# A change to a kernel

A Trainium2 kernel in Tile for eight cores. Each change is traced through the code before it is run; then its result is given, and at the end why.

## The inputs

From the reference program:

~~~python
D_MODEL = 2048
BATCH = 1
SEQ = 256
DEPTH = 2
BLOCK_Q = 128
RMS_EPS = 1e-6
ROPE_THETA = 10000.0
MASK_VALUE = -1e30
DA_HEADS = 8
DA_QK_DIM = 128
DA_V_DIM = 2 * DA_QK_DIM
DA_WIDTH = DA_HEADS * DA_V_DIM
LAMBDA_STD = 0.1
SB_HEADS = 16
SB_HEAD_DIM = 128
SB_WIDTH = SB_HEADS * SB_HEAD_DIM
SEGMENT_SIZES = (
    2 * DA_HEADS * DA_QK_DIM,
    2 * DA_HEADS * DA_QK_DIM,
    DA_WIDTH,
    DA_WIDTH,
    SB_WIDTH,
    SB_WIDTH,
    SB_WIDTH,
    SB_WIDTH,
    D_MODEL,
    D_MODEL,
)
IN_COLS = sum(SEGMENT_SIZES)
kernel_name = "hybrid_diffattn_stickbreaking_gated"
_drawn_inputs = setup_float32
def setup_float32(seed: int = 0) -> dict:
    key = jax.random.key(0)
    ks = jax.random.split(key, 13)
    f32 = jnp.float32
    x = jax.random.normal(ks[0], (BATCH, SEQ, D_MODEL), f32)
    norm_gain = 1.0 + 0.02 * jax.random.normal(ks[1], (DEPTH, D_MODEL), f32)
    w_in = jax.random.normal(ks[2], (DEPTH, D_MODEL, IN_COLS), f32) * D_MODEL ** -0.5
    qk_q_gain = 1.0 + 0.02 * jax.random.normal(ks[3], (DEPTH, DA_QK_DIM), f32)
    qk_k_gain = 1.0 + 0.02 * jax.random.normal(ks[4], (DEPTH, DA_QK_DIM), f32)
    lambda_q1 = LAMBDA_STD * jax.random.normal(ks[5], (DEPTH, DA_QK_DIM), f32)
    lambda_k1 = LAMBDA_STD * jax.random.normal(ks[6], (DEPTH, DA_QK_DIM), f32)
    lambda_q2 = LAMBDA_STD * jax.random.normal(ks[7], (DEPTH, DA_QK_DIM), f32)
    lambda_k2 = LAMBDA_STD * jax.random.normal(ks[8], (DEPTH, DA_QK_DIM), f32)
    subln_gain = 1.0 + 0.02 * jax.random.normal(ks[9], (DEPTH, DA_V_DIM), f32)
    w_branch_a = jax.random.normal(ks[10], (DEPTH, DA_WIDTH, D_MODEL), f32) * DA_WIDTH ** -0.5
    w_branch_b = jax.random.normal(ks[11], (DEPTH, SB_WIDTH, D_MODEL), f32) * SB_WIDTH ** -0.5
    w_out = jax.random.normal(ks[12], (DEPTH, D_MODEL, D_MODEL), f32) * D_MODEL ** -0.5
    return {"x": x, "norm_gain": norm_gain, "w_in": w_in,
            "qk_q_gain": qk_q_gain, "qk_k_gain": qk_k_gain,
            "lambda_q1": lambda_q1, "lambda_k1": lambda_k1,
            "lambda_q2": lambda_q2, "lambda_k2": lambda_k2,
            "subln_gain": subln_gain, "w_branch_a": w_branch_a,
            "w_branch_b": w_branch_b, "w_out": w_out}
def setup_float32(seed=0):
    import zlib
    import numpy as np
    out = dict(_drawn_inputs(seed))
    spreads = {}
    factors = {'norm_gain': 3.514,
     'qk_q_gain': 8.0,
     'qk_k_gain': 8.0,
     'lambda_k2': 7.793,
     'subln_gain': 8.0}
    for name, (base, spread) in spreads.items():
        noise = np.random.default_rng([zlib.crc32(name.encode()), seed]).standard_normal(out[name].shape)
        drawn = base * np.exp(spread * noise) if base else spread * noise
        out[name] = __import__('jax').numpy.asarray(drawn.astype(out[name].dtype))
    for name, factor in factors.items():
        out[name] = (out[name] * factor).astype(out[name].dtype)
    return out
def setup_inputs():
    return {k: jnp.asarray(v).astype(jnp.bfloat16) for k, v in setup_float32(0).items()}
~~~

## The kernel

This version passes the check below.

~~~python
import math
import ml_dtypes
import numpy as np
import concourse.bass as bass
from concourse import mybir
F32 = mybir.dt.float32
F32R = mybir.dt.float32r
F16 = mybir.dt.float16
BF = mybir.dt.bfloat16
I32 = mybir.dt.int32
AF = mybir.ActivationFunctionType
OP = mybir.AluOpType
AX = mybir.AxisListType
PE, ACT, DVE, POOL, SP = (
    mybir.EngineType.PE,
    mybir.EngineType.Activation,
    mybir.EngineType.DVE,
    mybir.EngineType.Pool,
    mybir.EngineType.SP,
)
EPS = 1e-6
NEG = -1e30
SCALE = 128**-0.5
def input_shard_spec():
    c = ("core_a", "core_b", "hbm")
    return {
        "w_branch_a": (None, None, c),
        "w_branch_b": (None, None, c),
        "w_out": (None, None, c),
    }
def _tables():
    d = 128
    inv = np.exp(-(np.arange(0, d, 2, dtype=np.float32) / d) * np.float32(math.log(10000.0))).astype(np.float32)
    ang = np.arange(256, dtype=np.float32)[:, None] * inv[None, :]
    t = np.stack([np.cos(ang), np.sin(ang)], 1).astype(np.float32)
    return np.ascontiguousarray(t.reshape(2, 128, 2, 64).transpose(1, 0, 2, 3)).astype(np.float32)
def _consts():
    i = np.arange(128)
    ident = np.eye(128, dtype=np.float32)
    causal = np.where(i[None, :] <= i[:, None], 0.0, NEG).astype(np.float32)
    strict_t = np.where(i[:, None] < i[None, :], 0.0, NEG).astype(np.float32)
    tri = np.where(i[:, None] >= i[None, :], -1.0, 0.0).astype(np.float32)
    ones = -np.ones((128, 128), np.float32)
    bf = np.ascontiguousarray(np.stack([ident, causal, strict_t, tri, ones], 1)).astype(ml_dtypes.bfloat16)
    return ident, bf
def kernel(tc, ins, outs):
    nc = tc.nc
    cos_sin = nc.inline_tensor(_tables(), name="rope_tables")
    f32c, bfc = _consts()
    const_np = nc.inline_tensor(f32c, name="const_mats")
    const_bf = nc.inline_tensor(bfc, name="const_bf")
    nc.scalar.preload_act_table_set("natural_log_exp_and_others")
    from contextlib import ExitStack
    with ExitStack() as st:
        one = st.enter_context(tc.tile_pool(name="one", bufs=1))
        wp = st.enter_context(tc.tile_pool(name="wp", bufs=16))
        tp2 = st.enter_context(tc.tile_pool(name="tp2", bufs=6))
        w32p = st.enter_context(tc.tile_pool(name="w32p", bufs=4))
        wk = st.enter_context(tc.tile_pool(name="wk", bufs=1))
        wk2 = st.enter_context(tc.tile_pool(name="wk2", bufs=2))
        sm = st.enter_context(tc.tile_pool(name="sm", bufs=4))
        ps = st.enter_context(tc.tile_pool(name="ps", bufs=1, space=bass.MemoryType.PSUM))
        def ptile(tag, shape=(128, 512), dt=F32, bufs=2):
            return ps.tile(list(shape), dt, tag=tag, name=tag, bufs=bufs)
        hg16 = [one.tile([128, 8, 256], F16, name=f"hg16_{b}") for b in range(2)]
        hg32 = [one.tile([128, 8, 257], F32R, name=f"hg32_{b}") for b in range(2)]
        gua = [one.tile([128, 8, 256], F16, name=f"gua{b}") for b in range(2)]
        gub = [one.tile([128, 8, 256], F16, name=f"gub{b}") for b in range(2)]
        gy = [one.tile([128, 8, 256], F16, name=f"gy{b}") for b in range(2)]
        gx = [t[:].bitcast(BF) for t in gua]
        G = [list(range(8))]
        NS = 4 * 3 + 4 + 2 + 2
        shared = [t[:] for grp in (hg16, hg32, gua, gub, gy) for t in grp]
        cc = st.enter_context(tc.collective(replica_groups=G, shared_outs=shared, sems=NS))
        st.enter_context(tc.manual_schedule(engines={PE, SP, POOL}))
        sems = list(cc.sems)
        def bcast(dst, src):
            s = sems.pop(0)
            inc = cc.remote_dma_broadcast_einops(dst, src, remote_sem=s, repeat="R p f -> S p R f")
            cc.wait_inc(s, inc, acquire=[dst])
        xt = [wp.tile([128, 2048], BF, tag="w", name=f"xt{b}") for b in range(2)]
        ident = one.tile([128, 128], F32, name="ident")
        bmat = one.tile([128, 5, 128], BF, name="bmat")
        nones = one.tile([128, 128], F32, name="nones")
        warm = wk.tile([128, 512], BF, tag="sz", name="warm")
        nc.vector.memset(warm[:], 0.0)
        nc.vector.memset(nones[:], -1.0)
        grow = one.tile([32, 128], BF, name="grow")
        grow2 = one.tile([14, 128], BF, name="grow2")
        cs = one.tile([128, 2, 2, 64], F32, name="cs")
        xo_in = one.tile([128, 2, 256], BF, name="xo_in")
        gains = one.tile([128, 2, 256], BF, name="gains")
        nc.scalar.dma_start(ident[:], const_np[:, :])
        nc.scalar.dma_start(grow[:], ins["norm_gain"].rearrange("l (k p) -> (l k) p", p=128))
        for b, lo, hi in ((0, 0, 256), (0, 256, 1024), (1, 0, 256), (0, 1024, 2048), (1, 256, 2048)):
            nc.sync.dma_start(xt[b][:, lo:hi], ins["x"][0, b * 128 : (b + 1) * 128, lo:hi])
        pid = nc.sync.partition_id()
        def load_gains():
            for i, name in enumerate(("qk_q_gain", "qk_k_gain")):
                nc.sync.dma_start(
                    gains[:, i, :], ins[name].rearrange("l c -> (l c)").unsqueeze(0).to_broadcast([128, 256])
                )
            nc.sync.dma_start(cs[:], cos_sin[:, :, :, :])
        def load_late():
            nc.sync.dma_start(bmat[:], const_bf[:, :, :])
            nc.sync.dma_start(
                grow2[0:2, :], ins["norm_gain"][1, bass.ds(pid * 256, 256)].rearrange("(j p) -> j p", p=128)
            )
            nc.sync.dma_start(grow2[2:6, :], ins["subln_gain"].rearrange("l (j p) -> (l j) p", p=128))
            for i, name in enumerate(("lambda_q1", "lambda_q2", "lambda_k1", "lambda_k2")):
                nc.sync.dma_start(grow2[6 + 2 * i : 8 + 2 * i, :], ins[name][:, :])
            nc.sync.dma_start(
                xo_in[:], ins["x"][0][:, bass.ds(pid * 256, 256)].rearrange("(b p) n -> p b n", p=128)
            )
        def seg_load(l, a, b2, nm, gate):
            tiles = []
            for i in range(4):
                t = wp.tile([128, 4, 512], BF, tag="w", name=f"w{nm}{l}_{i}")
                if gate and i == 0:
                    nc.gpsimd.memset(t[:, 0, 0:2], 0.0)
                for j, s in enumerate((a, b2)):
                    nc.sync.dma_start(
                        t[:, :, j * 256 : (j + 1) * 256],
                        ins["w_in"][l][i * 512 : (i + 1) * 512, bass.ds(pid * 256 + s * 2048, 256)].rearrange(
                            "(k p) n -> p k n", p=128
                        ),
                    )
                tiles.append(t)
            return tiles
        SEG = dict(qk=(0, 1), sqk=(4, 5), v=(2, 6), z=(3, 7), g=(9, 8))
        W = [{}, {}]
        def load(l, nm, gate=False):
            if nm in SEG:
                W[l][nm] = seg_load(l, *SEG[nm], nm, gate)
                return
            W[l][nm] = []
            if nm == "ab":
                for i in range(4):
                    t = wp.tile([128, 2, 4, 256], BF, tag="w", name=f"wab{l}_{i}")
                    for j, n2 in enumerate(("w_branch_b", "w_branch_a")):
                        nc.sync.dma_start(
                            t[:, j], ins[n2][l][i * 512 : (i + 1) * 512, :].rearrange("(k p) n -> p k n", p=128)
                        )
                    W[l][nm].append(t)
            else:
                for i in range(2):
                    t = wp.tile([128, 8, 256], BF, tag="w", name=f"wo{l}_{i}")
                    for j in range(2):
                        nc.sync.dma_start(
                            t[:, j * 4 : (j + 1) * 4],
                            ins["w_out"][l][i * 1024 + j * 512 : i * 1024 + (j + 1) * 512, :].rearrange(
                                "(k p) n -> p k n", p=128
                            ),
                        )
                    W[l][nm].append(t)
        def convert0():
            W[0]["qk32"] = []
            for i in range(4):
                t = w32p.tile([128, 4, 512], F32R, tag="w32", name=f"w32_0_{i}")
                w = W[0]["qk"][i]
                nc.vector.tensor_copy(t[:, 0, :], w[:, 0, :])
                a = nc.scalar.copy(t[:, 1, :], w[:, 1, :])
                for k in (2, 3):
                    nc.gpsimd.tensor_copy(t[:, k, :], w[:, k, :])
                with tc.issue_after(a.ins):
                    prep16(0, i)
                W[0]["qk32"].append(t)
            return a
        def convert1(after_act, after_dve):
            W[1]["qk32"] = []
            for i in range(4):
                t = w32p.tile([128, 4, 512], F32R, tag="w32", name=f"w32_1_{i}")
                w = W[1]["qk"][i]
                with tc.issue_after(after_act.ins), tc.issue_after(after_dve.ins):
                    for k in range(4):
                        if k % 2:
                            nc.scalar.copy(t[:, k, :], w[:, k, :])
                        else:
                            nc.vector.tensor_copy(t[:, k, :], w[:, k, :])
                W[1]["qk32"].append(t)
        id16 = one.tile([128, 128], F16, name="id16")
        idb, mcaus, mstrict, tri, nonesb = (bmat[:, i, :] for i in range(5))
        mean256 = one.tile([128, 128], F32R, name="mean256")
        gT = one.tile([128, 16], F32, name="gT")
        g2T = one.tile([128, 14], F32, name="g2T")
        gown = g2T[:, 0:2]
        growf = tp2.tile([32, 128], F32, tag="t2k", name="growf")
        grow2f = tp2.tile([14, 128], F32, tag="t2k", name="grow2f")
        epst = one.tile([128, 1], F32, name="epst")
        nc.vector.memset(epst[:], EPS)
        xoT = [one.tile([128, 256], F32, name=f"xoT{b}") for b in range(2)]
        NR = {}
        rstd, rp, eprp, ss, diag = {}, {}, {}, {}, {}
        def prep(b):
            ss[b] = sm.tile([128, 2], F32, tag="ss0", name="ss0")
            junk = tp2.tile([128, 256], BF, tag="t2k", name="junk")
            nc.scalar.activation(junk[:, 0:256], xt[b][:, 0:256], AF.Square, accum_out=ss[b][:, 0:1])
            v = sm.tile([128, 1], F32, tag="v0", name="v0")
            nc.vector.tensor_scalar(v[:], ss[b][:, 0:1], 1.0 / 256, EPS, OP.mult, OP.add)
            nc.scalar.activation(v[:], v[:], AF.Ln)
            rs = sm.tile([128, 1], F32, tag="rs0", name="rs0")
            nc.scalar.activation(rs[:], v[:], AF.Exp, scale=-0.5)
            r = one.tile([128, 1], F32, name=f"rp{b}")
            nc.vector.tensor_scalar(r[:].bitcast(I32), rs[:].bitcast(I32), 0x7F800000, None, OP.bitwise_and)
            rp[b] = r
            dg = wk2.tile([128, 128], BF, tag="diag", name="diag")
            nc.vector.tensor_scalar(dg[:], ident[:], r[:], None, OP.mult)
            if b == 0:
                nc.vector.tensor_copy(growf[:], grow[:])
                gps = ptile("pj", bufs=3)
                nc.tensor.transpose(gps[:, 0:32], growf[:], ident[0:32, 0:32])
                nc.vector.tensor_copy(gT[:], gps[:, 0:16])
            diag[b] = dg
        def flip(b, *idx):
            for i in idx:
                tp = ptile("tr")
                for k in range(4):
                    kk = i * 4 + k
                    nc.tensor.matmul(
                        tp[:, k * 128 : (k + 1) * 128], xt[b][:, kk * 128 : (kk + 1) * 128], diag[b][:],
                        start=True, stop=True,
                    )
                if b == 0 and i % 2:
                    for k in range(4):
                        kk = i * 4 + k
                        nc.scalar.activation(
                            hg32[b][:, kk // 2, (kk % 2) * 128 : (kk % 2) * 128 + 128],
                            tp[:, k * 128 : (k + 1) * 128], AF.Copy, scale=gT[:, kk : kk + 1],
                        )
                    continue
                nc.vector.tensor_tensor(
                    hg32[b][:, 2 * i : 2 * i + 2, 0:256].rearrange("p r (j t) -> p r j t", j=2),
                    tp[:].rearrange("p (r j t) -> p r j t", r=2, j=2),
                    gT[:, i * 4 : i * 4 + 4].rearrange("p (r j) -> p r j", r=2).unsqueeze(3)
                    .to_broadcast([128, 2, 2, 128]), OP.mult,
                )
        def prep16(b, *idx):
            for i in idx:
                nc.scalar.copy(hg16[b][:, 2 * i : 2 * i + 2, :], hg32[b][:, 2 * i : 2 * i + 2, 0:256].bitcast(F32))
        def exact(b):
            r = rp[b]
            nc.scalar.activation(junkl[:, 0:1792], xt[b][:, 256:2048], AF.Square, accum_out=ss[b][:, 1:2])
            e = one.tile([128, 1], F32, name=f"eprp{b}")
            nc.vector.tensor_scalar(e[:], r[:], r[:], EPS, OP.mult, OP.mult)
            eprp[b] = e
            sv = sm.tile([128, 1], F32, tag="sv", name="sv")
            nc.vector.tensor_tensor(sv[:], ss[b][:, 0:1], ss[b][:, 1:2], OP.add)
            nc.vector.tensor_scalar(sv[:], sv[:], r[:], r[:], OP.mult, OP.mult)
            nc.vector.tensor_scalar(sv[:], sv[:], 1.0 / 2048, e[:], OP.mult, OP.add)
            nc.scalar.activation(sv[:], sv[:], AF.Ln)
            rd = one.tile([128, 1], F32, name=f"rstd0_{b}")
            nc.scalar.activation(rd[:], sv[:], AF.Exp, scale=-0.5)
            rstd[0, b] = rd
        def rows(l, b):
            n = 2 if l == 0 else 1
            dg = wk2.tile([128, 2, 128], F32, tag="dgr", name="dgr")
            for i, c in enumerate((rstd[l, b], rp[b])[:n]):
                nc.vector.tensor_scalar(dg[:, i], ident[:], c[:], None, OP.mult)
            tp = ptile("tr")
            nc.tensor.matmul(tp[:, 0 : n * 128], nones[:], dg[:, 0:n], start=True, stop=True)
            NR[l, b] = one.tile([128, n, 128], F32, name=f"NR{l}{b}")
            nc.vector.tensor_copy(NR[l, b][:], tp[:, 0 : n * 128].rearrange("p (n t) -> p n t", n=n))
        def late_consts():
            nc.vector.tensor_copy(id16[:], ident[:])
            nc.vector.tensor_scalar(mean256[:], nones[:], -1.0 / 256, None, OP.mult)
            nc.vector.tensor_copy(grow2f[:], grow2[:])
            gps = ptile("ov", bufs=1)
            nc.tensor.transpose(gps[:, 0:14], grow2f[:], ident[0:14, 0:14])
            nc.vector.tensor_copy(g2T[:], gps[:, 0:14])
            lp = sm.tile([128, 4], F32, tag="lp", name="lp", bufs=1)
            nc.vector.tensor_tensor(lp[:], g2T[:, 6:10], g2T[:, 10:14], OP.mult)
            return gps, lp
        def late_consts2(gps, lp):
            nc.tensor.matmul(gps[:, 16:20], nones[:], lp[:], start=True, stop=True)
            le = sm.tile([128, 4], F32, tag="le", name="le", bufs=1)
            nc.scalar.activation(le[:], gps[:, 16:20], AF.Exp, scale=-1.0)
            for l in range(2):
                li = 0.8 - 0.6 * math.exp(-0.3 * l)
                nlam[l] = one.tile([128, 1], F32, name=f"nlam{l}")
                nc.vector.tensor_tensor(nlam[l][:], le[:, 2 + l : 3 + l], le[:, l : l + 1], OP.subtract)
                nc.vector.tensor_scalar(nlam[l][:], nlam[l][:], li, None, OP.subtract)
                nsg[l] = one.tile([128, 2], F32, name=f"nsg{l}")
                nc.vector.tensor_scalar(nsg[l][:], g2T[:, 2 + 2 * l : 4 + 2 * l], li - 1.0, None, OP.mult)
        def own_x():
            for b in range(2):
                tp = ptile("tr")
                for j in range(2):
                    nc.tensor.matmul(
                        tp[:, j * 128 : (j + 1) * 128], xo_in[:, b, j * 128 : (j + 1) * 128], idb, start=True, stop=True
                    )
                nc.vector.tensor_copy(xoT[b][:], tp[:, 0:256])
        CT, ST, nsg, nlam = {}, {}, {}, {}
        def tables(l):
            gf = sm.tile([128, 2, 128], F32, tag="gf", name="gf", bufs=1)
            nc.gpsimd.tensor_scalar(gf[:, 0], gains[:, 0, l * 128 : (l + 1) * 128], SCALE, None, OP.mult)
            nc.gpsimd.tensor_copy(gf[:, 1], gains[:, 1, l * 128 : (l + 1) * 128])
            gfn = sm.tile([128, 2, 64], F32, tag="gfn", name="gfn", bufs=1)
            nc.gpsimd.tensor_scalar(gfn[:], gf[:, :, 64:128], -1.0, None, OP.mult)
            for b in range(2):
                CT[l, b] = one.tile([128, 2, 128], F32, name=f"CT{l}{b}")
                ST[l, b] = one.tile([128, 2, 128], F32, name=f"ST{l}{b}")
                for i in range(2):
                    nc.gpsimd.tensor_tensor(
                        CT[l, b][:, i, :].rearrange("p (h d) -> p h d", h=2), gf[:, i].rearrange("p (h d) -> p h d", h=2),
                        cs[:, b, 0:1, :].to_broadcast([128, 2, 64]), OP.mult,
                    )
                    nc.gpsimd.tensor_tensor(ST[l, b][:, i, 0:64], cs[:, b, 1, :], gfn[:, i], OP.mult)
                    nc.gpsimd.tensor_tensor(ST[l, b][:, i, 64:128], cs[:, b, 1, :], gf[:, i, 0:64], OP.mult)
        def h16(b, k):
            return hg16[b][:, k // 2, (k % 2) * 128 : (k % 2) * 128 + 128]
        def h32(b, k):
            return hg32[b][:, k // 2, (k % 2) * 128 : (k % 2) * 128 + 128]
        def chunk(t, k):
            return t[:, k // 2, (k % 2) * 128 : (k % 2) * 128 + 128]
        def projT(b, wt, mid=None):
            p = ptile("pj", bufs=3)
            for k in range(16):
                if mid and k in mid:
                    mid[k]()
                for g in range(4):
                    nc.tensor.matmul(
                        p[:, g * 128 : (g + 1) * 128], wt[k // 4][:, k % 4, g * 128 : (g + 1) * 128], h16(b, k),
                        start=(k == 0 and g == 0), stop=(k == 15 and g == 3), skip_group_check=True,
                    )
            return p
        KT, SKT, V = {}, {}, {}
        for l in range(2):
            KT[l] = wk.tile([128, 2, 256], F32, tag="KT", name="KT")
            SKT[l] = wk.tile([128, 2, 256], F16, tag="SKT", name="SKT")
            V[l] = wk.tile([128, 2, 512], F16, tag="V", name="V")
        class Blk:
            def __init__(s, l, b):
                s.l, s.b, s.nk = l, b, b + 1
                s.tok = slice(b * 128, (b + 1) * 128)
            def Q(s, *others, pre=None, mid=None):
                blks = (s,) + others
                for t in blks:
                    t.qp = ptile("pj", bufs=3)
                for i in range(4):
                    for t in blks:
                        if pre:
                            pre(i, t.b)
                        for k in range(4 * i, 4 * i + 4):
                            if mid and k in mid:
                                mid[k]()
                            nc.tensor.matmul(
                                t.qp[:], h32(t.b, k), W[s.l]["qk32"][i][:, k % 4, :], start=(k == 0), stop=(k == 15)
                            )
            def R(s):
                l, b = s.l, s.b
                sred = sm.tile([128, 1], F32, tag="sred", name="sred")
                nc.vector.tensor_reduce(
                    sred[:], hg32[b][:, :, 256:257].bitcast(F32).rearrange("p r o -> p (r o)"), AX.X, OP.add
                )
                nc.vector.tensor_scalar(sred[:], sred[:], -1.0 / 2048, eprp[b][:], OP.mult, OP.add)
                nc.scalar.activation(sred[:], sred[:], AF.Ln)
                rd = one.tile([128, 1], F32, name=f"rstd1_{b}")
                nc.scalar.activation(rd[:], sred[:], AF.Exp, scale=-0.5)
                rstd[l, b] = rd
                rows(l, b)
            def QP(s):
                l, b, p = s.l, s.b, s.qp
                r = rstd[l, b]
                r2 = sm.tile([128, 1], F32, tag="r2", name="r2")
                nc.vector.tensor_scalar(r2[:], r[:], r[:], 1.0 / 128, OP.mult, OP.mult)
                sqj = wk.tile([128, 128], F32, tag="sqj", name="sqj")
                ss4 = sm.tile([128, 4], F32, tag="ss4", name="ss4")
                for g in range(4):
                    nc.scalar.activation(
                        sqj[:], p[:, g * 128 : (g + 1) * 128], AF.Square, accum_out=ss4[:, g : g + 1]
                    )
                nc.vector.tensor_scalar(ss4[:], ss4[:], r2[:], EPS, OP.mult, OP.add)
                nc.scalar.activation(ss4[:], ss4[:], AF.Ln)
                r4 = sm.tile([128, 4], F32, tag="r4", name="r4")
                nc.scalar.activation(r4[:], ss4[:], AF.Exp, scale=-0.5)
                nc.vector.tensor_scalar(r4[:], r4[:], r[:], None, OP.mult)
                qn = tp2.tile([128, 4, 128], F32, tag="t2k", name="qn")
                nc.vector.tensor_tensor(
                    qn[:], p[:].rearrange("p (g d) -> p g d", g=4), r4[:].unsqueeze(2).to_broadcast([128, 4, 128]),
                    OP.mult,
                )
                ta = tp2.tile([128, 4, 128], F32, tag="t2k", name="ta")
                tb = tp2.tile([128, 4, 128], F32, tag="t2k", name="tb")
                def v4(t):
                    return t[:].rearrange("p (i m) d -> p i m d", i=2)
                ct, sn = CT[l, b], ST[l, b]
                nc.vector.tensor_tensor(
                    v4(ta), v4(qn), ct[:].unsqueeze(2).to_broadcast([128, 2, 2, 128]), OP.mult
                )
                for lo, ro in ((0, 64), (64, 0)):
                    nc.vector.tensor_tensor(
                        v4(tb)[:, :, :, lo : lo + 64], v4(qn)[:, :, :, ro : ro + 64],
                        sn[:, :, lo : lo + 64].unsqueeze(2).to_broadcast([128, 2, 2, 64]), OP.mult,
                    )
                nc.vector.tensor_tensor(ta[:], ta[:], tb[:], OP.add)
                s.qr = ta
            def QT(s):
                tp = ptile("tr")
                for g in range(4):
                    nc.tensor.transpose(tp[:, g * 128 : (g + 1) * 128], s.qr[:, g], ident[:])
                s.qT = wk2.tile([128, 2, 128], F32, tag="qT", name="qT")
                nc.vector.tensor_copy(s.qT[:], tp[:, 0:256].rearrange("p (m t) -> p m t", m=2))
                nc.scalar.copy(KT[s.l][:, :, s.tok], tp[:, 256:512].rearrange("p (m t) -> p m t", m=2))
            def DS(s):
                l, b, N, kT = s.l, s.b, s.nk * 128, KT[s.l]
                sc = ptile("sc")
                scv = sc[:, 0 : 2 * N].rearrange("p (m k) -> p m k", m=2)
                for m in range(2):
                    nc.tensor.matmul(scv[:, m, :], s.qT[:, m, :], kT[:, m, 0:N], start=(m == 0), stop=False,
                                     skip_group_check=True)
                    nc.tensor.matmul(scv[:, m, b * 128 : N], idb, mcaus, start=False, stop=(m == 1),
                                     skip_group_check=True)
                mx = sm.tile([128, 2], F32, tag="mx", name="mx")
                nc.vector.tensor_reduce(mx[:], scv, AX.X, OP.max, negate=True)
                pr = tp2.tile([128, 2, 256], F32, tag="t2k", name="pr")
                s2 = sm.tile([128, 2], F32, tag="s2", name="s2")
                for m in range(2):
                    nc.scalar.activation(
                        pr[:, m, 0:N], scv[:, m, :], AF.Exp, bias=mx[:, m : m + 1], accum_out=s2[:, m : m + 1]
                    )
                rc = sm.tile([128, 2], F32, tag="rc", name="rc")
                nc.vector.reciprocal(rc[:], s2[:])
                nc.vector.tensor_scalar(pr[:, 1, 0:N], pr[:, 1, 0:N], rc[:, 1:2], nlam[l][:], OP.mult, OP.mult)
                s.a16 = wk2.tile([128, 256], F16, tag="a16", name="a16")
                nc.vector.scalar_tensor_tensor(
                    s.a16[:, 0:N], pr[:, 0, 0:N], rc[:, 0:1], pr[:, 1, 0:N], OP.mult, OP.add
                )
            def AT(s):
                N = s.nk * 128
                tp = ptile("tr", (128, 512), F16)
                for kt in range(s.nk):
                    nc.tensor.transpose(tp[:, kt * 128 : (kt + 1) * 128], s.a16[:, kt * 128 : (kt + 1) * 128], id16[:])
                s.aT = wk2.tile([128, 256], F16, tag="aT", name="aT")
                nc.vector.tensor_copy(s.aT[:, 0:N], tp[:, 0:N])
            def K(s, mid=None):
                s.kp = projT(s.b, W[s.l]["sqk"], mid)
            def K2(s, o, mid):
                s.kp, o.kp = ptile("pj", bufs=3), ptile("sc")
                for i in range(4):
                    if i in mid:
                        mid[i]()
                    for t in (s, o):
                        for k in range(4 * i, 4 * i + 4):
                            for g in range(4):
                                nc.tensor.matmul(
                                    t.kp[:, g * 128 : (g + 1) * 128], W[s.l]["sqk"][i][:, k % 4, g * 128 : (g + 1) * 128],
                                    h16(t.b, k), start=(k == 0 and g == 0), stop=(k == 15 and g == 3),
                                    skip_group_check=True,
                                )
            def KP(s):
                p = s.kp
                nr = NR[s.l, s.b][:, 0:1, :].to_broadcast([128, 2, 128])
                s.sqT = wk2.tile([128, 2, 128], F16, tag="sqT", name="sqT")
                nc.vector.scalar_tensor_tensor(
                    s.sqT[:], p[:, 0:256].rearrange("p (m t) -> p m t", m=2), -SCALE, nr, OP.mult, OP.mult
                )
                nc.vector.scalar_tensor_tensor(
                    SKT[s.l][:, :, s.tok], p[:, 256:512].rearrange("p (m t) -> p m t", m=2), -1.0, nr, OP.mult, OP.mult
                )
            def SS(s):
                b, nk, N, skT = s.b, s.nk, s.nk * 128, SKT[s.l]
                s.sc = sc = ptile("sc")
                scv = sc[:, 0 : 2 * N].rearrange("p (h k q) -> p h k q", h=2, k=nk)
                for h in range(2):
                    for kt in range(nk):
                        diag = kt == b
                        nc.tensor.matmul(
                            scv[:, h, kt], skT[:, h, kt * 128 : (kt + 1) * 128], s.sqT[:, h, :],
                            start=(h == 0 and kt == 0), stop=False, skip_group_check=True,
                        )
                        if diag:
                            nc.tensor.matmul(scv[:, h, kt], idb, mstrict, start=False, stop=(h == 1),
                                             skip_group_check=True)
                zc = tp2.tile([128, 512], F32, tag="t2k", name="zc")
                nc.vector.tensor_scalar(zc[:, 0 : 2 * N], sc[:, 0 : 2 * N], 40.0, None, OP.min)
                nc.scalar.activation(zc[:, 0 : 2 * N], zc[:, 0 : 2 * N], AF.Exp)
                nc.scalar.activation(zc[:, 0 : 2 * N], zc[:, 0 : 2 * N], AF.Ln, bias=1.0)
                nc.vector.tensor_tensor(zc[:, 0 : 2 * N], zc[:, 0 : 2 * N], sc[:, 0 : 2 * N], OP.max)
                s.spt = tp2.tile([128, 2, 512], BF, tag="t2k", name="spt")
                nc.scalar.copy(s.spt[:, 0, 0 : 2 * N], zc[:, 0 : 2 * N])
                nc.vector.tensor_tensor(
                    s.spt[:, 1, 0 : 2 * N], zc[:, 0 : 2 * N], s.spt[:, 0, 0 : 2 * N], OP.subtract
                )
            def SC(s):
                nk, N, sc = s.nk, s.nk * 128, s.sc
                scv = sc[:, 0 : 2 * N].rearrange("p (h k q) -> p h k q", h=2, k=nk)
                for part in range(2):
                    spv = s.spt[:, part, 0 : 2 * N].rearrange("p (h k q) -> p h k q", h=2, k=nk)
                    for h in range(2):
                        for kt in range(nk):
                            nc.tensor.matmul(scv[:, h, kt], tri, spv[:, h, kt], start=False, stop=False,
                                             skip_group_check=True)
                            if kt == 0 and nk == 2:
                                nc.tensor.matmul(scv[:, h, 0], nonesb, spv[:, h, 1], start=False, stop=False,
                                                 skip_group_check=True)
                s.wT = wk2.tile([128, 512], F16, tag="wT", name="wT")
                nc.scalar.activation(s.wT[:, 0 : 2 * N], sc[:, 0 : 2 * N], AF.Exp)
            def Vp(s, mid=None):
                p = ptile("pj", bufs=3)
                for k in range(16):
                    if mid and k in mid:
                        mid[k]()
                    nc.tensor.matmul(p[:], h16(s.b, k), W[s.l]["v"][k // 4][:, k % 4, :], start=(k == 0),
                                     stop=(k == 15))
                nc.scalar.activation(V[s.l][:, s.b, :], p[:], AF.Copy, scale=rstd[s.l, s.b][:])
            def OUT(s):
                nk, vv = s.nk, V[s.l]
                wv = s.wT[:, 0 : 2 * nk * 128].rearrange("p (h k q) -> p h k q", h=2, k=nk)
                s.ov = ov = ptile("ov", bufs=1)
                for h in range(2):
                    for kt in range(nk):
                        nc.tensor.matmul(
                            ov[:, 256 + h * 128 : 384 + h * 128], vv[:, kt, 256 + h * 128 : 384 + h * 128],
                            wv[:, h, kt], start=(kt == 0), stop=(kt == nk - 1),
                        )
                for j in range(2):
                    for kt in range(nk):
                        nc.tensor.matmul(
                            ov[:, j * 128 : (j + 1) * 128], vv[:, kt, j * 128 : (j + 1) * 128],
                            s.aT[:, kt * 128 : (kt + 1) * 128], start=(kt == 0), stop=(kt == nk - 1),
                        )
                s.oj = wk.tile([128, 256], F32R, tag="oj", name="oj")
                nc.scalar.activation(s.oj[:], ov[:, 0:256], AF.Square)
            def RO(s):
                tp = ptile("tr")
                for j in range(2):
                    nc.tensor.matmul(tp[:, 0:128], mean256[:], s.oj[:, j * 128 : (j + 1) * 128], start=(j == 0),
                                     stop=(j == 1))
                ro = wk.tile([128, 128], F32, tag="ro", name="ro")
                nc.scalar.activation(ro[:], tp[:, 0:128], AF.Ln, bias=epst[:])
                nc.scalar.activation(ro[:], ro[:], AF.Exp, scale=-0.5)
                s.on = wk.tile([128, 2, 128], F32, tag="on", name="on")
                nc.vector.tensor_tensor(
                    s.on[:], s.ov[:, 0:256].rearrange("p (j t) -> p j t", j=2),
                    ro[:].unsqueeze(1).to_broadcast([128, 2, 128]), OP.mult,
                )
            def sig(s, p, out):
                z = tp2.tile([128, 512], F32, tag="t2k", name="z")
                nc.vector.tensor_tensor(
                    z[:].rearrange("p (g t) -> p g t", g=4), p[:].rearrange("p (g t) -> p g t", g=4),
                    NR[s.l, s.b][:, 0:1, :].to_broadcast([128, 4, 128]), OP.mult,
                )
                nc.vector.tensor_scalar(out[:], z[:], 40.0, None, OP.min)
                nc.scalar.activation(out[:], out[:], AF.Exp)
                nc.scalar.activation(out[:], out[:], AF.Ln, bias=1.0)
                nc.scalar.activation(out[:], out[:], AF.Exp, scale=-1.0)
                return z
            def Z(s, mid=None):
                p = projT(s.b, W[s.l]["z"], mid)
                nz = tp2.tile([128, 512], F32, tag="t2k", name="nz")
                z = s.sig(p, nz)
                s.sz = wk.tile([128, 512], F32, tag="sz", name="sz")
                nc.vector.scalar_tensor_tensor(
                    s.sz[:, 256:512], z[:, 256:512], -1.0, nz[:, 256:512], OP.mult, OP.mult
                )
                for j in range(2):
                    nc.vector.scalar_tensor_tensor(
                        s.sz[:, j * 128 : (j + 1) * 128], z[:, j * 128 : (j + 1) * 128], nsg[s.l][:, j : j + 1],
                        nz[:, j * 128 : (j + 1) * 128], OP.mult, OP.mult,
                    )
            def U(s):
                s.Ub()
                s.Ua()
            def Ub(s):
                b = s.b
                pay = wk.tile([128, 256], F16, tag="payb", name="payb")
                nc.vector.tensor_tensor(pay[:], s.ov[:, 256:512], s.sz[:, 256:512], OP.mult)
                bcast(gub[b][:], pay[:])
            def Ua(s):
                b = s.b
                pay = wk.tile([128, 256], F16, tag="paya", name="paya")
                nc.vector.tensor_tensor(pay[:], s.on[:].rearrange("p j t -> p (j t)"), s.sz[:, 0:256], OP.mult)
                bcast(gua[b][:], pay[:])
            def Gt(s, mid=None):
                p = projT(s.b, W[s.l]["g"], mid)
                s.gg = wk.tile([128, 512], F32, tag="gg", name="gg")
                s.sig(p, s.gg)
            def B(s, mid=None):
                b, wt = s.b, W[s.l]["ab"]
                p = ptile("pj", bufs=3)
                for i, src in enumerate((gub, gua)):
                    if i == 1 and mid:
                        mid()
                    for k in range(16):
                        for j in range(2):
                            nc.tensor.matmul(
                                p[:, i * 256 + j * 128 : i * 256 + (j + 1) * 128],
                                wt[k // 4][:, i, k % 4, j * 128 : (j + 1) * 128], chunk(src[b], k),
                                start=(i == 0 and k == 0 and j == 0), stop=(i == 1 and k == 15 and j == 1),
                                skip_group_check=True,
                            )
                yt = tp2.tile([128, 512], F32, tag="t2k", name="yt")
                nc.vector.tensor_tensor(yt[:], p[:], s.gg[:], OP.mult)
                pay = wk.tile([128, 256], F16, tag="payy", name="payy")
                nc.vector.tensor_tensor(pay[:], yt[:, 0:256], yt[:, 256:512], OP.add)
                bcast(gy[b][:], pay[:])
            def Bh(s, j):
                b, wt = s.b, W[s.l]["ab"]
                p = ptile("pj", bufs=3)
                for i, src in enumerate((gub, gua)):
                    for k in range(16):
                        nc.tensor.matmul(
                            p[:, i * 128 : (i + 1) * 128], wt[k // 4][:, i, k % 4, j * 128 : (j + 1) * 128],
                            chunk(src[b], k), start=(k == 0), stop=(k == 15),
                        )
                yt = tp2.tile([128, 2, 128], F32, tag="t2k", name="yt")
                nc.vector.tensor_tensor(
                    yt[:], p[:, 0:256].rearrange("p (i t) -> p i t", i=2),
                    s.gg[:].rearrange("p (i j t) -> p i j t", i=2, j=2)[:, :, j], OP.mult,
                )
                pay = wk2.tile([128, 128], F16, tag="payh", name="payh")
                nc.vector.tensor_tensor(pay[:], yt[:, 0], yt[:, 1], OP.add)
                bcast(gy[b][:, :, j * 128 : (j + 1) * 128], pay[:])
            def O(s):
                b, wt = s.b, W[s.l]["o"]
                p = ptile("pj", bufs=3)
                for k in range(16):
                    for j in range(2):
                        nc.tensor.matmul(
                            p[:, j * 128 : (j + 1) * 128], wt[k // 8][:, k % 8, j * 128 : (j + 1) * 128],
                            chunk(gy[b], k), start=(k == 0 and j == 0), stop=(k == 15 and j == 1),
                            skip_group_check=True,
                        )
                nc.vector.tensor_tensor(xoT[b][:], p[:, 0:256], xoT[b][:], OP.add)
                xs = wk.tile([128, 2, 128], F32, tag="xs", name="xs")
                nc.vector.scalar_tensor_tensor(
                    xs[:], xoT[b][:].rearrange("p (j t) -> p j t", j=2), -1.0,
                    NR[0, b][:, 1:2, :].to_broadcast([128, 2, 128]), OP.mult, OP.mult,
                )
                pay = wk.tile([128, 256], F16, tag="payx", name="payx")
                s.pay32 = wk.tile([128, 257], F32R, tag="payx32", name="payx32")
                for j in range(2):
                    nc.scalar.activation(pay[:, j * 128 : (j + 1) * 128], xs[:, j], AF.Copy, scale=gown[:, j : j + 1])
                    s.last_dve = nc.vector.tensor_scalar(
                        s.pay32[:, j * 128 : (j + 1) * 128], xs[:, j], gown[:, j : j + 1], None, OP.mult
                    )
                bcast(hg16[b][:], pay[:])
                s.xq = wk.tile([128, 2, 128], F32, tag="xq", name="xq")
                s.last_act = nc.scalar.activation(s.xq[:], xs[:], AF.Square)
            def OS(s):
                tp = ptile("tr")
                for j in range(2):
                    nc.tensor.matmul(tp[:, 0:1], s.xq[:, j], nones[:, 0:1], start=(j == 0), stop=(j == 1))
                nc.vector.tensor_copy(s.pay32[:, 256:257].bitcast(F32), tp[:, 0:1])
                bcast(hg32[s.b][:], s.pay32[:])
            def F(s, halves):
                b, wt = s.b, W[s.l]["o"]
                n = 256 // halves
                ps_ = [ptile("pj", bufs=3) for _ in range(halves)]
                for j in range(2):
                    hf = j * halves // 2
                    nc.tensor.matmul(
                        ps_[hf][:, j * 128 - hf * n : (j + 1) * 128 - hf * n], xoT[b][:, j * 128 : (j + 1) * 128], ident[:],
                        start=(j == 0 or halves == 2), stop=False, skip_group_check=True,
                    )
                order = list(range(0, 16, 2)) + list(range(1, 16, 2))
                for hf, p in enumerate(ps_):
                    for k in order:
                        nc.tensor.matmul(
                            p[:, 0:n], chunk(gy[b], k), wt[k // 8][:, k % 8, hf * n : (hf + 1) * n],
                            start=False, stop=(k == 15), skip_group_check=True,
                        )
                    xf = wk2.tile([128, 256], BF, tag="xf", name="xf")
                    nc.vector.tensor_copy(xf[:, 0:n], p[:, 0:n])
                    bcast(gx[b][:, :, hf * n : (hf + 1) * n], xf[:, 0:n])
                nc.sync.dma_start(
                    outs[0][0, b * 128 : (b + 1) * 128, :].rearrange("p (r f) -> p r f", r=8), gx[b]
                )
        a0, a1, c0, c1 = Blk(0, 0), Blk(0, 1), Blk(1, 0), Blk(1, 1)
        load(0, "qk")
        junkl = wp.tile([128, 2048], BF, tag="w", name="junkl")
        load_gains()
        wps = ptile("ov", bufs=1)
        def keep_warm(n):
            for _ in range(n):
                nc.tensor.matmul(wps[:], warm[:, 0:128], warm[:], start=True, stop=True)
        keep_warm(7)
        prep(0)
        for i in range(4):
            flip(0, i)
            keep_warm(1)
        prep(1)
        for i in range(4):
            flip(1, i)
            keep_warm(1)
        last = convert0()
        with tc.issue_after(last.ins):
            exact(0)
            exact(1)
        load(0, "sqk")
        load_late()
        for nm in ("v", "z", "g", "ab", "o"):
            load(0, nm)
        tables(0)
        a0.Q(a1)
        with tc.issue_after(last.ins):
            prep16(1, 0, 1, 2, 3)
        a0.QP()
        lc = []
        a0.K2(a1, {3: lambda: (rows(0, 0), rows(0, 1))})
        a0.KP()
        a1.KP()
        a1.QP()
        tables(1)
        a0.Vp({2: a0.SS, 8: lambda: (a0.QT(), lc.extend(late_consts())), 14: a1.QT})
        late_consts2(*lc)
        a0.DS()
        a1.Vp({3: a0.SC, 7: a1.SS, 10: a1.DS, 14: a0.AT})
        own_x()
        a1.SC()
        a0.OUT()
        a0.Z({3: a0.RO, 8: a1.AT})
        a0.U()
        load(1, "sqk", True)
        a1.Z()
        a1.OUT()
        a0.Gt({5: a1.RO})
        a1.U()
        a0.B()
        load(1, "qk", True)
        a1.Gt()
        a0.O()
        convert1(a0.last_act, a0.last_dve)
        a1.B(a0.OS)
        load(1, "v", True)
        c0.K()
        c0.R()
        a1.O()
        c0.KP()
        c0.SS()
        c0.Q(mid={8: lambda: (a1.OS(), [load(1, nm, nm == "z") for nm in ("z", "g", "ab", "o")]), 12: c0.SC})
        c0.QP()
        c0.Vp()
        c1.K({8: c0.QT})
        c1.R()
        c1.KP()
        c0.DS()
        c1.Q(mid={6: c1.SS, 13: c0.AT})
        c1.QP()
        c1.Vp({4: c0.OUT, 10: c0.RO, 12: c1.SC})
        c0.Z({7: c1.QT})
        c0.U()
        c1.DS()
        c0.Gt()
        c1.Z({2: c1.AT, 6: c1.OUT, 12: c1.RO})
        c1.U()
        c0.B()
        c1.Gt()
        c1.Bh(0)
        c1.Bh(1)
        c0.F(1)
        c1.F(2)
~~~

## The check

Each version is built for the chip and then run in the instruction-level simulator with its race detector on. The run must end, and the outputs must be finite and agree with the reference within bounds. A version can fail by a data race, a semaphore race, a deadlock, NaN or inf, wrong values, a read of memory that it has not written, or a refusal by the build. The simulator fills memory that was never written with NaN and refuses most reads of bytes that still belong to an earlier tile. Tile gives a tile its slot at its first write; tiles of one tag take their slots in the order in which the code first writes them, while other ready work may be reordered; a deadlock over slots is found when the kernel is built.

## Change 1, to the kernel above

~~~diff
--- before.py
+++ after.py
@@ -116,7 +116,7 @@
             tiles = []
             for i in range(4):
                 t = wp.tile([128, 4, 512], BF, tag="w", name=f"w{nm}{l}_{i}")
-                if gate and i == 0:
+                if gate and i == gate - 1:
                     nc.gpsimd.memset(t[:, 0, 0:2], 0.0)
                 for j, s in enumerate((a, b2)):
                     nc.sync.dma_start(
@@ -129,7 +129,7 @@
             return tiles
         SEG = dict(qk=(0, 1), sqk=(4, 5), v=(2, 6), z=(3, 7), g=(9, 8))
         W = [{}, {}]
-        def load(l, nm, gate=False):
+        def load(l, nm, gate=0):
             if nm in SEG:
                 W[l][nm] = seg_load(l, *SEG[nm], nm, gate)
                 return
@@ -205,22 +205,22 @@
             rp[b] = r
             dg = wk2.tile([128, 128], BF, tag="diag", name="diag")
             nc.vector.tensor_scalar(dg[:], ident[:], r[:], None, OP.mult)
-            if b == 0:
-                nc.vector.tensor_copy(growf[:], grow[:])
-                gps = ptile("pj", bufs=3)
-                nc.tensor.transpose(gps[:, 0:32], growf[:], ident[0:32, 0:32])
-                nc.vector.tensor_copy(gT[:], gps[:, 0:16])
             diag[b] = dg
+        def gains_T():
+            nc.vector.tensor_copy(growf[:], grow[:])
+            gps = ptile("pj", bufs=3)
+            nc.tensor.transpose(gps[:, 0:32], growf[:], ident[0:32, 0:32])
+            nc.vector.tensor_copy(gT[:], gps[:, 0:16])
         def flip(b, *idx):
             for i in idx:
-                tp = ptile("tr")
+                tp = ptile("tr" if i < 2 else "sc")
                 for k in range(4):
                     kk = i * 4 + k
                     nc.tensor.matmul(
                         tp[:, k * 128 : (k + 1) * 128], xt[b][:, kk * 128 : (kk + 1) * 128], diag[b][:],
                         start=True, stop=True,
                     )
-                if b == 0 and i % 2:
+                if (b == 0 and i % 2) or (b == 1 and i == 1):
                     for k in range(4):
                         kk = i * 4 + k
                         nc.scalar.activation(
@@ -676,13 +676,11 @@
                 nc.tensor.matmul(wps[:], warm[:, 0:128], warm[:], start=True, stop=True)
         keep_warm(7)
         prep(0)
-        for i in range(4):
-            flip(0, i)
-            keep_warm(1)
+        gains_T()
         prep(1)
-        for i in range(4):
-            flip(1, i)
-            keep_warm(1)
+        flip(0, 0, 1, 2, 3)
+        flip(1, 0, 1, 2, 3)
+        keep_warm(2)
         last = convert0()
         with tc.issue_after(last.ins):
             exact(0)
@@ -702,33 +700,30 @@
         a1.KP()
         a1.QP()
         tables(1)
-        a0.Vp({2: a0.SS, 8: lambda: (a0.QT(), lc.extend(late_consts())), 14: a1.QT})
-        late_consts2(*lc)
-        a0.DS()
-        a1.Vp({3: a0.SC, 7: a1.SS, 10: a1.DS, 14: a0.AT})
+        a0.Vp({2: a0.SS, 8: a0.QT, 12: lambda: lc.extend(late_consts()), 14: a1.QT})
+        a1.Vp({1: lambda: (late_consts2(*lc), a0.DS()), 4: a0.SC, 7: a1.SS, 10: a1.DS, 14: a0.AT})
         own_x()
-        a1.SC()
         a0.OUT()
-        a0.Z({3: a0.RO, 8: a1.AT})
+        a0.Z({3: a0.RO, 6: a1.SC, 12: a1.AT})
         a0.U()
-        load(1, "sqk", True)
+        load(1, "sqk", 3)
         a1.Z()
         a1.OUT()
         a0.Gt({5: a1.RO})
         a1.U()
         a0.B()
-        load(1, "qk", True)
+        load(1, "qk", 1)
         a1.Gt()
         a0.O()
         convert1(a0.last_act, a0.last_dve)
         a1.B(a0.OS)
-        load(1, "v", True)
+        load(1, "v", 1)
         c0.K()
         c0.R()
         a1.O()
         c0.KP()
         c0.SS()
-        c0.Q(mid={8: lambda: (a1.OS(), [load(1, nm, nm == "z") for nm in ("z", "g", "ab", "o")]), 12: c0.SC})
+        c0.Q(mid={8: lambda: (a1.OS(), [load(1, nm, int(nm == "z")) for nm in ("z", "g", "ab", "o")]), 12: c0.SC})
         c0.QP()
         c0.Vp()
         c1.K({8: c0.QT})
@@ -742,7 +737,7 @@
         c0.U()
         c1.DS()
         c0.Gt()
-        c1.Z({2: c1.AT, 6: c1.OUT, 12: c1.RO})
+        c1.Z({4: c1.AT, 8: c1.OUT, 13: c1.RO})
         c1.U()
         c0.B()
         c1.Gt()
~~~

### Trace

1. The hunks, in order.
 - `seg_load`: the Pool memset of `t[:, 0, 0:2]` moves from tile 0 to tile `gate - 1`. Tag "w", 16 slots.
 - `load`: default `gate=0`.
 - `prep`: the `b == 0` block becomes `gains_T()` (growf, a "pj" bank, gT).
 - `flip`: i = 2, 3 use tag "sc" instead of "tr"; (b=1, i=1) is evacuated by ScalarE.
 - Start: `gains_T`, `prep(1)`, eight flips, then `keep_warm(2)`.
 - Layer 0: `late_consts` at k=12, `late_consts2` and `a0.DS` inside `a1.Vp` at k=1, `a0.SC` at 4, `a1.SC` inside `a0.Z` at 6, `a1.AT` at 12.
 - `load(1,"sqk",3)`; the other gates become integers.
 - `c1.Z` callbacks become 4, 8, 13.

2. PSUM budget. Tags are pj (3), tr (2), sc (2), ov (1): 8 banks of 2 KiB. `flip` allocates `ptile("sc")` as [128,512] F32, which is one bank, and adds no tag. The total stays 8, which is what the Trainium skill's PSUM page gives per partition.

3. PE order at the start. `keep_warm(7)` uses ov. `gains_T` transposes growf with `ident[0:32,0:32]` into pj; growf has all 32 rows written from grow, DMA'd whole. gT is [128,16] from gps columns 0..15. The flips read `gT[:, kk]` after that copy in code order. `diag[0]` and `diag[1]` come from `wk2` tag "diag", 2 slots, and both are now live together: 2 tiles in 2 slots, so neither evicts the other. Does `prep(1)` need anything that `flip(0)` produces? It uses xt[1], ss0 (4 slots), v0, rs0, and junk on t2k. It does not.

4. t2k slots, 6: growf, grow2f, junk, junk, and so on. First-write order before: junk(0), growf, junk(1), ..., grow2f in late_consts. After: junk(0), growf, junk(1), with grow2f still later. The two junks and growf occupy three slots, all released early. grow2f's first write moves from k=8 to k=12 of `a0.Vp`. Between them come QP's qn, ta, tb for both blocks, and SS's zc and spt. a1's ta (qr) is live until a1.QT at k=14, and a0's ta until a0.QT at k=8. Live at k=12: a1.qr, a0.spt (until a0.SC), and grow2f. Slots rotate through free ones, so at most about four are live. No slot cycle arises: grow2f waits only on tiles whose readers are earlier.

5. sc slots, 2: flip(0,2), flip(0,3), flip(1,2), flip(1,3), each released by its evacuation. Then K2's `o.kp` takes sc, read by a1.KP. Then a0.SS takes sc (held to a0.SC), and a0.DS takes sc in `a1.Vp` at k=1 (released after exp). a0.SC at 4 releases the first. a1.SS at 7 takes sc, held until a1.SC, now in `a0.Z` at k=6. a1.DS at 10 takes the other. Question: does anything ask for a third sc before a1.SC? own_x uses tr, OUT uses ov, Z uses pj, RO uses tr. None does, and c0.SS comes much later.

6. pj slots, 3. At a0.Vp: a0.qp and a1.qp were read by QP, and kp by KP. All three are consumed before the Vp matmuls through DVE/ACT work that does not depend on later PE work: a1.QP reads only qp and rstd. a0.Z and a1.Vp likewise.

7. ov slot, 1. wps (keep_warm) is written last by `keep_warm(2)` after the flips. late_consts takes ov as gps: transpose to `gps[:,0:14]`, then the lp matmul into columns 16..19 in late_consts2, at a1.Vp k=1. lp needs the DVE copy of `gps[:,0:14]`, ordered by Tile. The next ov is a0.OUT, after le's exp. Are nlam and nsg defined before use? a0.DS reads `nlam[l]` and the lambda calls late_consts2 first; nsg is read in Z. `lc` is extended at k=12 of a0.Vp and unpacked in a1.Vp, later. id16 is written in late_consts and first used in a0.AT at 14 of a1.Vp. mean256 is used in RO, later. `bmat` is used by a0.SS at k=2 through mstrict, as before.

8. QT live data: qT is wk2, 2 slots (a0, a1). a0.QT at k=8 writes KT token half 0; a1.QT at 14 writes half 1; DS reads `kT[:,m,0:N]`, N=128 for a0. a0.DS follows a1.QT in code. aT: a0.AT at 14 of a1.Vp and a1.AT at 12 of a0.Z, 2 slots; a16 2 slots. wT: a0.SC and a1.SC, 2 slots; a0.OUT is between them and reads a0's. a1.OUT after a1.Z needs a1.wT and a1.aT, both written inside a0.Z. a0.OUT reads V token half 0 only, written after a0.Vp.

9. t2k pressure across the move of a1.SC. a1.spt lives from a1.SS to a0.Z k=6. Live then: a1.spt, plus a0/a1.pr until a16. `sig`'s z and nz come after projT. nz's first write follows SC in code, so no tile waits on a later one. a1.SC's PE work at k=6 waits on spt, made by ACT/DVE from sc, independent of a0.Z.

10. a0.RO at k=3 reads s.oj, made by ACT from ov. ov is then held until a0.U reads `s.ov`; a1.OUT takes ov after a0.U and a1.Z. Unchanged. The `on` tile has one slot: a0.on is read in a0.U, a1.RO comes in a0.Gt, after.

11. Manual-schedule engines are PE, SP and POOL. The Pool memset gates the SP queue and orders Pool. With gate=3, the memset goes on sqk tile 2 of layer 1. Allocation of w, 16 slots in order: xt0, xt1, qk 4, junkl, sqk 4, v 4 make 15, z0 takes the 16th, then z1–z3, g 4, ab 4, o 2; then sqk1 4. Tiles 0 and 1 of sqk now get a DMA as first write, without the Pool memset before it.

12. Question: what does the memset close? Without it the SP DMA itself must wait on the slot's earlier readers, and Tile emits that wait. Its effect is that Pool takes the wait on the old tile's release and the DMAs follow through it. Could tiles 0 and 1 overwrite live bytes? Tile tracks WAR per tile, so a slot's release precedes the first write on any engine. Which tiles are freed? In first-write order slots freed by xt/qk/junkl/sqk are reused by z1.. and later; sqk1 tiles 0–2 take slots of earlier layer-0 tiles (sqk, v), whose readers K2 and Vp precede `load(1,"sqk",3)` in PE order. No wait depends on a later load: a1.Z needs z tiles already requested.

13. Does Pool stall anything? Pool issues, after the memset, broadcasts: the remote DMA's issue engine is not in the printed lines. a0.U's bcasts are before the load and a1.U's after. The memset on tile 2 waits for a slot whose readers are PE work of layer 0. If that is z's tile, the reader is a1.Z, itself free of Pool dependence beyond a0.U. No cycle.

14. Count it: at `load(1,"sqk")` the requested tiles are 2+4+1+4+4+4+4+4+2 = 29, so 13 reused slots come from the first 13: xt0, xt1, qk4, junkl, sqk4, v0, v1. sqk1 then takes v2, v3, z0, z1. Tiles 0 and 1 wait for a1.Vp, tile 2 for a1.Z: the gate sits exactly where the wait becomes late. Slots can be freed in another order, but every such release still precedes a1.Gt.

15. flip (b=1, i=1) via ACT writes `hg32[1][:, kk//2, ...]`, kk 4..7, ranks 2 and 3: same bytes as the DVE form. AF.Copy with a pointer scale is already used for b=0. prep16 and Q read after it. ACT: in code order flips precede convert0, whose `issue_after` chains only later work. tr for i<2 and sc for i≥2 alternate between two slots each.

16. HAM warmth loss costs only time. c1.Z callbacks 4, 8, 13: c1.AT needs a16 from c1.DS, earlier; OUT after AT; c1.SC ran in c1.Vp; RO after OUT. ov: c0's was read in c0.U, earlier. All k are within 0..15, so every callback runs. `a0.K2`'s key 3 is unchanged.

17. Weighing. The riskiest new access is the ungated DMA into sqk1 tiles 0 and 1, closed by Tile's slot release before the first write and the earlier PE readers. Next is the sc tile held over own_x and OUT, closed because no third sc is requested. No fault follows from the printed lines; the forecast is a pass, with residual risk in waits on the SP queue.

Verdict before the run: it passes the check (chance of passing: 83 in 100).

### Result

The version passed the check.

## Why change 1 passed

A near version read memory that it had not written, or went out of bounds:

~~~text
concourse.bass_interp.WorkerFailure: Worker process crashed during simulation: 1 (exit code 1), 2 (exit code 1), 3 (exit code 1), 4 (exit code 1), 5 (exit code 1), 6 (exit code 1), 7 (exit code 1), 8 (exit code 1)
Worker 1 raised RuntimeError: Attempt to read data for sbuf tensor gT_158 (id: 29) accessed memory that's uninitialized
(The other workers' errors are in this exception's `raised`, and on stderr.)
~~~

From that version to this one:

~~~diff
--- before.py
+++ after.py
@@ -677,8 +677,7 @@
         keep_warm(7)
         prep(0)
-        flip(0, 0)
         gains_T()
         prep(1)
-        flip(0, 1, 2, 3)
+        flip(0, 0, 1, 2, 3)
         flip(1, 0, 1, 2, 3)
         keep_warm(2)
~~~

The easiest break is the first read of `gT`. The change moves its only writer, `nc.vector.tensor_copy(gT[:], gps[:, 0:16])`, out of `prep(0)` into `gains_T`, so its place now depends on the call order. Both branches of `flip` read it: `scale=gT[:, kk : kk + 1]` on ScalarE and `gT[:, i * 4 : i * 4 + 4]` on VectorE. The version calls `gains_T()` right after `prep(0)`, before `flip(0, 0, 1, 2, 3)`, so the write is traced before every read and Tile orders the reads behind it.

The near version put `flip(0, 0)` ahead of `gains_T()`. For b = 0, i = 0 the VectorE branch reads `gT[:, 0:4]` with no write before it in the code. Tile draws a dependency from an earlier access only, so the read had no writer to wait for. The message names `gT_158` as uninitialized, and that call order is the only thing that differs. This rule comes from the code's call order and the message.

The PSUM side also holds: `flip` borrows "sc" without adding a tag, and a0.SS, a0.DS, a1.SS and a1.DS stay within its two slots.

On a chip. No chip run of this version is shown, and a pass in the simulator leaves that open.

The trace in hindsight. The forecast was right. Step 3 decided it: gT is copied before the flips in code order. Step 2 and step 5 close the banks. Step 14's count holds: the terms sum to 29, and the first 13 are xt 2, qk 4, junkl 1, sqk 4, v0 and v1; its mapping assumes that slots are freed in that order, as the step itself allows. Step 12 is false where it says "sqk1 tiles 0–2 take slots of earlier layer-0 tiles (sqk, v)", whose readers precede the load. Tile 2 is the 32nd "w" tile and needs 16 releases, while xt, qk, junkl, sqk and v make only 15, so in any order it waits for a z tile at the earliest, and the last reader of z, `a1.Z()`, stands after `load(1, "sqk", 3)`. The wait still ends, because a1.Z reads only z tiles requested earlier. Step 6 is wrong that a1.QP "reads only qp and rstd": it also reads the `CT` and `ST` tables that `tables(0)` makes on Pool, which need no later PE work, so its conclusion stands. Step 13 rested on a guess about the broadcast's issuing engine. The result settles the doubt over the partly ungated sqk tiles in the simulator only.

To carry over. When a constant's producer is moved out of a helper into its own function, check that its call stands before the first reader in code order, since Tile orders a read only behind writes already traced.
